# A change to a kernel

A Trainium2 kernel in raw Bass. Each change is traced through the code before it is run; then its result is given, and at the end why.

## The inputs

From the reference program:

~~~python
D_MODEL = 1024
BATCH = 1
SEQ = 256
DEPTH = 2
WINDOWS = (128, 512, 2048)
DILATIONS = (1, 4, 16)
N_GROUPS = 3
HEADS_PER_GROUP = 8
HEAD_DIM = 128
N_ATTN_HEADS = N_GROUPS * HEADS_PER_GROUP
ATTN_OUT_WIDTH = HEADS_PER_GROUP * HEAD_DIM
QKV_WIDTH = N_GROUPS * 3 * HEADS_PER_GROUP * HEAD_DIM
NUM_BUCKETS = 32
MAX_DISTANCE = 2048
LRU_WIDTH = D_MODEL
LRU_BLOCKS = 4
LRU_BLOCK_WIDTH = LRU_WIDTH // LRU_BLOCKS
LRU_CONV_WIDTH = 4
LRU_C = 8.0
D_FF = 3 * D_MODEL
FFN_CONV_WIDTH = 3
RMS_EPS = 1e-6
NEG_INF = -1e30
N_ATTN_LAYERS = (DEPTH + 1) // 2
N_LRU_LAYERS = DEPTH // 2
DEPTH_2 = 1
CTX_LEN = 256
GRID_W = 64
N_HEADS_GDN = 4
N_HEADS_RET = 4
W_GDN = N_HEADS_GDN * HEAD_DIM
W_RET = N_HEADS_RET * HEAD_DIM
MIX_WIDTH = W_GDN + W_RET
IN_COLS = 4 * W_GDN + 4 * N_HEADS_GDN + 4 * W_RET
CONV_K = 5
CHUNK = 64
D_FF_2 = ((8 * D_MODEL + 3 * 256 - 1) // (3 * 256)) * 256
ROPE_THETA = 10000.0
ROPE_SEQ_PAIRS = 16
ROPE_ROW_PAIRS = 24
ROPE_COL_PAIRS = 24
NORM_EPS = 1e-6
def setup_inputs(seed=0):
    out = dict(first_inputs(seed))
    for name, value in second_inputs(seed + 1).items():
        if name != "x":
            out[name + "_2"] = value
    return out
def setup_inputs(seed=0):
    import zlib
    import numpy as np
    out = dict(_drawn_inputs(seed))
    spreads = {}
    factors = {'lru_ga_b': 8.0,
     'lru_gx_b': 8.0,
     'ada_b_2': 3.05,
     'norm_mix_g_2': 3.425,
     'norm_ffn_g_2': 3.069,
     'gdn_a_log_2': 3.271,
     'gdn_norm_g_2': 8.0,
     'ret_norm_g_2': 6.952}
    for name, (base, spread) in spreads.items():
        noise = np.random.default_rng([zlib.crc32(name.encode()), seed]).standard_normal(out[name].shape)
        drawn = base * np.exp(spread * noise) if base else spread * noise
        out[name] = jnp.asarray(drawn.astype(out[name].dtype))
    for name, factor in factors.items():
        out[name] = (out[name] * factor).astype(out[name].dtype)
    return out
~~~

## The kernel

This version passes the check below. Parts that the changes do not touch are left out, as marked.

~~~python
from contextlib import ExitStack
import numpy as np
import concourse.bass as bass
from concourse import mybir
F32 = mybir.dt.float32
F32R = mybir.dt.float32r
ALU = mybir.AluOpType
ACT = mybir.ActivationFunctionType
AX = mybir.AxisListType
P = 128
D = 1024
KT = D // P
TT = 2
S = TT * P
EPS = 1e-6
NS = 3
SLOT = 4096
HD_SCALE = float(P) ** -0.5
GROUPS = 3
HEADS = 8
DILATIONS = (1, 4, 16)
BAND = 128
# ... lines 23 to 28 stand in the diff
FF2 = 2816
FT2 = FF2 // P
H4 = 4
NG = 16
TT2 = 4
BLK = 16
NB = P // BLK
NPARTS, PARTS_AT = 3, 13312
# ... lines 37 to 63 left out
def stream_order():
    ada = [("ada", i, 0) for i in range(12)]
# ... lines 66 to 75 left out
def build_program(nc, A, out):
    ctx = ExitStack()
    with ctx:
# ... lines 79 to 81 left out
        def S_(name):
            if name not in sems:
                sems[name] = ctx.enter_context(nc.semaphore(name))
            return sems[name]
        ring = sb("ring", [P, NS, SLOT])
        x = sb("x", [P, TT, D])
        gains = sb("gains", [P, 2, D])
# ... lines 89 to 95 left out
        small = sb("small", [P, 192])
        smallp = sb("smallp", [P, 64])
# ... lines 98 to 109 left out
        def region(start, *shape):
            n = int(np.prod(shape))
            assert start + n <= ARENA, (start, shape)
            v = arena[:, start:start + n]
            if len(shape) == 1:
                return v
            names = "abcd"[:len(shape)]
            return v.rearrange(f"p ({' '.join(names)}) -> p {' '.join(names)}",
                               **{k: m for k, m in zip(names, shape)})
# ... lines 119 to 124 stand in the diff
        L = [region(9216 + 1152 * b, GROUPS, 384) for b in range(2)]
        PT = region(11520, 9, P)
# ... lines 127 to 150 left out
        class Norm:
            def __init__(self, index, col, src, scaled, dst, gain, shift, ready, banks=(4, 5, 6, 7), split=False):
# ... lines 153 to 172 stand in the diff
                        last = nc.tensor.transpose(o, self.scaled[:, t, k * P:(k + 1) * P], ident)
                        if t == TT - 1 and k % 2:
                            last.then_inc(S_("norm_transposed"), 1)
            def evacuate_parts(self, eng, which):
                for b in range(KT // 2):
                    if which == 0:
                        eng.wait_ge(S_("norm_transposed"), KT // 2 * self.index + b + 1)
                        for k in (2 * b, 2 * b + 1):
                            last = nc.scalar.activation(hparts[:, 0, k, :], ps[:, self.banks[b], (k % 2) * S:(k % 2 + 1) * S], ACT.Identity,
                                                        scale=self.gain(k), bias=self.shift(k) if self.shift else 0.0)
                        last.then_inc(S_("norm_out_scalar"), 1)
                    else:
                        eng.wait_ge(S_("norm_out_scalar"), KT // 2 * self.index + b + 1)
                        for k in (2 * b, 2 * b + 1):
                            src = ps[:, self.banks[b], (k % 2) * S:(k % 2 + 1) * S]
# ... lines 188 to 198 left out
            def evacuate(self, eng, which):
                if self.split:
                    return self.evacuate_parts(eng, which)
                for k in range(KT):
                    if k // 2 % 2 != which:
                        continue
                    eng.wait_ge(S_("norm_transposed"), KT // 2 * self.index + k // 2 + 1)
                    src = ps[:, self.banks[k // 2], (k % 2) * S:(k % 2 + 1) * S]
                    done = S_(("norm_out_scalar", "norm_out_vector")[which])
                    if which == 0:
                        b = self.shift(k) if self.shift else 0.0
                        nc.scalar.activation(self.dst[:, k, :], src, ACT.Identity, scale=self.gain(k), bias=b).then_inc(done, 1)
                    elif self.shift:
                        nc.vector.tensor_scalar(self.dst[:, k, :], src, self.gain(k), self.shift(k), ALU.mult, ALU.add).then_inc(done, 1)
                    else:
                        nc.vector.tensor_scalar(self.dst[:, k, :], src, self.gain(k), None, ALU.mult).then_inc(done, 1)
            def bank_done(self, eng, b):
                eng.wait_ge(S_("norm_out_vector"), KT // 2 * self.index + b + 1)
            def done(self, eng):
                eng.wait_ge(S_("norm_out_scalar"), KT // 2 * (self.index + 1))
                eng.wait_ge(S_("norm_out_vector"), KT // 2 * (self.index + 1))
        def rstd(pool, name, index, col):
# ... lines 221 to 231 stand in the diff
            for n in range(units_split["high"], end):
                chunk, weights, inputs, ready = UNITS[n]
                if n == 0 or UNITS[n - 1][0] != chunk:
                    landed(act, chunk)
                if inputs is not None:
                    ready(act)
                if n >= NPARTS:
                    act.wait_ge(S_("parts_used"), n - NPARTS + 1)
                last = nc.scalar.activation(unit_weights(n, 0, weights), weights, ACT.Copy)
                if inputs is not None:
                    last = nc.scalar.activation(parts[:, n % NPARTS, 0, D:D + S], inputs, ACT.Copy)
                last.then_inc(S_("high_parts"), 1)
            units_split["high"] = max(units_split["high"], end)
        def low_parts(dve, end):
            for n in range(units_split["low"], end):
                _, weights, inputs, _ = UNITS[n]
                dve.wait_ge(S_("high_parts"), n + 1)
                last = nc.vector.tensor_tensor(unit_weights(n, 1, weights), weights, unit_weights(n, 0, weights), ALU.subtract)
                if inputs is not None:
                    last = nc.vector.tensor_tensor(parts[:, n % NPARTS, 1, D:D + S], inputs, parts[:, n % NPARTS, 0, D:D + S], ALU.subtract)
                last.then_inc(S_("low_parts"), 1)
            units_split["low"] = max(units_split["low"], end)
# ... lines 254 to 258 left out
        class SplitUp:
# ... lines 260 to 265 left out
            def upto(self, j):
                return self.first + 4 * (j + 1) + NPARTS
            def done(self, eng, j):
                eng.wait_ge(S_("parts_used"), self.first + 4 * (j + 1))
            def tensor(self, pe, norm):
                for j in range(len(self.chunks)):
                    if j >= 2:
                        self.out_waits(pe, j - 2)
                    for n in range(4):
                        u = self.first + 4 * j + n
                        pe.wait_ge(S_("low_parts"), u + 1)
                        for k in range(KT):
                            if j == 0 and n == 0 and k % 2 == 0:
                                norm.bank_done(pe, k // 2)
                            for w_part, x_part in ((0, 1), (0, 0), (1, 0)):
                                last = nc.tensor.matmul(ps[:, 4 + 2 * (j % 2) + n // 2, (n % 2) * S:(n % 2 + 1) * S],
                                                        parts[:, u % NPARTS, w_part, k * P:(k + 1) * P], hparts[:, x_part, k, :],
                                                        start=k == 0 and x_part == 1, stop=k == KT - 1 and w_part == 1)
                                if n == 3 and k == 0 and x_part == 1:
                                    last.then_inc(S_("chunk_used"), 1)
                        last.then_inc(S_("parts_used"), 1)
        class SplitAttention:
# ... lines 288 to 298 left out
            def at(self, i, n):
                return min(self.first + 4 * i + n, self.end)
            def done(self, eng, i, units):
                eng.wait_ge(S_("parts_used"), self.first + 4 * i + units)
            def tensor(self, pe, i, banks, norm):
                for n in range(4):
                    u = self.first + 4 * i + n
                    pe.wait_ge(S_("low_parts"), u + 1)
                    frees = n == 3
                    if i == 0:
                        norm.bank_done(pe, n)
                    if self.chunks[i][0] == "V":
                        for k in (2 * n, 2 * n + 1):
                            w0 = k % 2 * 512
                            for t in range(TT):
                                for x_part, w_part in ((1, 0), (0, 0), (0, 1)):
                                    last = nc.tensor.matmul(ps[:, banks[t], :], hparts[:, x_part, k, t * P:(t + 1) * P],
                                                            parts[:, u % NPARTS, w_part, w0:w0 + 512],
                                                            start=k == 0 and x_part == 1, stop=k == KT - 1 and w_part == 1)
                                    if frees:
                                        last.then_inc(S_("chunk_used"), 1)
                                        frees = False
                    else:
                        for k in range(KT):
                            for w_part, x_part in ((0, 1), (0, 0), (1, 0)):
                                last = nc.tensor.matmul(ps[:, banks[n // 2], (n % 2) * S:(n % 2 + 1) * S],
                                                        parts[:, u % NPARTS, w_part, k * P:(k + 1) * P], hparts[:, x_part, k, :],
                                                        start=k == 0 and x_part == 1, stop=k == KT - 1 and w_part == 1)
                                if frees:
                                    last.then_inc(S_("chunk_used"), 1)
                                    frees = False
                    last.then_inc(S_("parts_used"), 1)
        class SplitLru:
# ... lines 332 to 337 left out
            def at(self, n):
                return self.first + n
            def done(self, eng, units):
                eng.wait_ge(S_("parts_used"), self.first + units)
            def tensor(self, pe, i, norm=None):
                for n in range(4):
                    u = self.first + 4 * i + n
                    pe.wait_ge(S_("low_parts"), u + 1)
                    for k in range(KT):
                        if norm and n == 0 and k % 2 == 0:
                            norm.bank_done(pe, k // 2)
                        for w_part, x_part in ((0, 1), (0, 0), (1, 0)):
                            last = nc.tensor.matmul(ps[:, 4 + 2 * (i % 2) + n // 2, (n % 2) * S:(n % 2 + 1) * S],
                                                    parts[:, u % NPARTS, w_part, k * P:(k + 1) * P], hparts[:, x_part, k, :],
                                                    start=k == 0 and x_part == 1, stop=k == KT - 1 and w_part == 1)
                            if n == 3 and k == 0 and x_part == 1:
                                last.then_inc(S_("chunk_used"), 1)
                    last.then_inc(S_("parts_used"), 1)
        class SplitProjection:
# ... lines 357 to 362 left out
            def scalar(self, act):
                high_parts(act, self.first + self.tiles)
            def vector(self, dve):
                low_parts(dve, self.first + self.tiles)
# ... lines 367 to 378 left out
            def tensor(self, pe):
                tail = self.tiles - NPARTS
                for kk in range(tail):
                    pe.wait_ge(S_("low_parts"), self.first + kk + 1)
                    self.products(kk, 0, kk % 4 == 3)
                    self.products(kk, 1, False).then_inc(S_("parts_used"), 1)
                for kk in range(tail, self.tiles):
                    pe.wait_ge(S_("low_parts"), self.first + kk + 1)
                    last = self.products(kk, 0, kk % 4 == 3 or kk == self.tiles - 1)
                last.then_inc(S_("first_rows"), 1)
                for kk in range(tail, self.tiles):
                    self.products(kk, 1, False).then_inc(S_("parts_used"), 1)
            def rows_done(self, eng, t):
                if t == 0:
                    eng.wait_ge(S_("first_rows"), self.number + 1)
                else:
                    eng.wait_ge(S_("parts_used"), self.first + self.tiles)
        class Residual:
            def __init__(self, index, col, gain, product, normed=True, gain_ready=None):
                self.index, self.col, self.gain, self.normed, self.gain_ready = index, col, gain, normed, gain_ready
                self.product = product
            def y_ready(self, eng, t):
                if isinstance(self.product, SplitProjection):
                    self.product.rows_done(eng, t)
                elif t == 0:
                    eng.wait_ge(S_("out_y"), 1)
                else:
# ... lines 406 to 441 stand in the diff
        p_mix0 = SplitProjection(0, [("wo", i, 0) for i in range(2)], oT, KT, lambda e, kk: e.wait_ge(S_("oT"), HEADS))
        up_ffn0 = SplitUp([("up", 0, j) for j in range(12)], lambda e, j: e.wait_ge(S_("conv"), j + 1))
        p_ffn0 = SplitProjection(1, [("down", 0, i) for i in range(6)], aT, FT, lambda e, kk: e.wait_ge(S_("aT"), kk // 2 + 1))
        lin1 = SplitLru([("lin", i, 0) for i in range(4)])
        p_mix1 = SplitProjection(2, [("lout", i, 0) for i in range(2)], lT, KT, lambda e, kk: e.wait_ge(S_("lT"), kk // 2 + 1))
        up_ffn1 = SplitUp([("up", 1, j) for j in range(12)], lambda e, j: e.wait_ge(S_("conv"), 12 + j + 1))
# ... lines 448 to 450 left out
        r_mix0 = Residual(0, 2, gains[:, 0, :], p_mix0, gain_ready=gain_ready(0))
        r_ffn0 = Residual(1, 6, gains[:, 1, :], p_ffn0, gain_ready=gain_ready(1))
        r_mix1 = Residual(2, 10, gains[:, 0, :], p_mix1, gain_ready=gain_ready(2))
        r_ffn1 = Residual(3, 14, gains[:, 1, :], p_ffn1, gain_ready=gain_ready(3))
        r_mix2 = Residual(4, 20, gates[:, 0, :], ("wo2", 0, 0), normed=False, gain_ready=lambda e: e.wait_ge(S_("ada_out"), 12))
        r_ffn2 = Residual(5, 24, gates[:, 1, :], p_ffn2, normed=False, gain_ready=lambda e: e.wait_ge(S_("ada_out"), 12))
        n_mix0 = Norm(0, 0, x, xn, hT, lambda k: pcol("mix_pre", k), None, lambda e, t: e.wait_ge(S_("x_in"), 16), split=True)
        n_ffn0 = Norm(1, 4, x, xn, hT, lambda k: pcol("ffn_pre", k), None, r_mix0.x_ready, split=True)
        n_mix1 = Norm(2, 8, x, xn, hT, lambda k: pcol("mix_pre", 8 + k), None, r_ffn0.x_ready, split=True)
        n_ffn1 = Norm(3, 12, x, xn, hT, lambda k: pcol("ffn_pre", 8 + k), None, r_mix1.x_ready, split=True)
# ... lines 461 to 549 left out
        n_ctx = Norm(4, 16, ctxx, ctxx, hT2[:, :, 0:S], lambda k: modc[:, 8 + k:9 + k], lambda k: modT[:, k, 1:2],
                     lambda e, t: (e.wait_ge(S_("ctx_in"), 16), r_ffn1.x_ready(e, t)))
# ... lines 552 to 559 left out
        def _(sp):
# ... lines 561 to 578 left out
            for t in range(TT):
                sp.wait_ge(S_("final"), t + 1)
                sp.dma_start(out[t * P:(t + 1) * P, :], xn[:, t, :]).then_inc(S_("stored"), 16)
            sp.wait_ge(S_("stored"), 16 * TT)
# ... lines 583 to 589 stand in the diff
                    pool.wait_ge(S_("out_gained"), TT * (i - 1))
                pool.dma_start(gains[:, i % 2, :], A["gains"][i:i + 1, :].to_broadcast([P, D])).then_inc(S_("gain"), 16)
                pool.wait_ge(S_("gain"), 16 * (i + 1))
            nc.gpsimd.memset(condT[:, :, :], 0.0).then_inc(S_("cond_zero"), 1)
            n_mix0.pool(pool)
            for i in range(2):
                pool.dma_start(gates[:, i, :], A["ada_gate_b"][i:i + 1, :].to_broadcast([P, D])).then_inc(S_("gate_bias_in"), 16)
            load_gain(0)
            load_gain(1)
            r_mix0.pool(pool)
            n_ffn0.pool(pool)
            load_gain(2)
            r_ffn0.pool(pool)
            n_mix1.pool(pool)
            load_gain(3)
# ... lines 605 to 610 stand in the diff
            pool.wait_ge(S_("lengths"), 1)
            nc.gpsimd.tensor_tensor(rsq[:, 0:24], rsq[:, 0:24], smallp[:, 31:32].to_broadcast([P, 24]), ALU.pow).then_inc(S_("lengths_r"), 1)
            pool.wait_ge(S_("trans_v"), 10)
# ... lines 614 to 626 left out
            def heads_rstd(i, c, n):
                pool.wait_ge(S_("head_var"), i)
                nc.gpsimd.tensor_tensor(small[:, c:c + n], small[:, c:c + n], smallp[:, 31:32].to_broadcast([P, n]), ALU.pow).then_inc(S_("head_rstd"), 1)
# ... lines 630 to 657 left out
        def _(act):
# ... lines 659 to 674 left out
            for kind, a, g in ORDER:
                if kind in "VK":
                    i = CHUNK[(kind, a, g)]
                    for n in range(2):
# ... lines 679 to 685 left out
                        src = ps[:, unit % 3, :]
# ... lines 687 to 690 left out
                        else:
# ... lines 692 to 694 left out
                            if n == 0:
                                dst = dst.rearrange("p (t q) -> p t q", q=P)[:, :, ::-1]
                                src = src.rearrange("p (t q) -> p t q", q=P)
                        nc_a.activation(dst, src, ACT.Copy).then_inc(S_("proj_out"), 1)
# ... lines 699 to 701 left out
                elif kind == "S":
                    act.wait_ge(S_("logits"), a + 1)
                    for t, c in ((1, slice(0, 256)), (0, slice(256, 384))):
                        last = nc_a.activation(L[a % 2][:, :, c], L[a % 2][:, :, c], ACT.Exp, bias=small[:, 80 + t:81 + t],
                                               accum_out=small[:, 82 + t:83 + t])
                        last.then_inc(S_("exps"), 1)
                elif kind == "T":
                    if a:
                        act.wait_ge(S_("head_out"), a)
                    for n, m in ((0, 4), (1, 4), (2, 1)):
                        act.wait_ge(S_("pT"), 3 * a + n + 1)
                        src = ps[:, 6 + n % 2, 0:m * P].rearrange("p (a b) -> p a b", a=m)
                        nc_a.activation(PT[:, 4 * n:4 * n + m, :], src, ACT.Copy).then_inc(S_("pT_out"), 1)
# ... lines 715 to 717 left out
            def gated_ffn(layer, up):
                for j in range(12):
# ... lines 720 to 722 left out
                    for n in range(4):
                        ft = 2 * j + n % 2 + FT * (n // 2)
                        src = ps[:, 4 + 2 * (j % 2) + n // 2, (n % 2) * S:(n % 2 + 1) * S]
                        last = nc_a.activation(u[j % 2][:, n, :], src, ACT.Identity,
                                               scale=pcol("ffn_conv_w", (layer * 3 + 2) * 48 + ft), bias=pcol("ffn_conv_b", layer * 48 + ft))
                    last.then_inc(S_("tap"), 1)
                    high_parts(act, up.upto(j) + 1)
                    act.wait_ge(S_("conv"), 12 * layer + j + 1)
# ... lines 731 to 741 stand in the diff
            act.wait_ge(S_("lam_abs"), 1)
# ... lines 743 to 753 stand in the diff
                lin1.done(act, 2 * i + 2)
                for n in range(2):
                    ft = 2 * i + n
                    nc_a.activation(xc[:, ft, :], ps[:, 4 + i, n * S:(n + 1) * S], ACT.Identity,
                                    scale=pcol("lru_conv_w", 24 + ft), bias=pcol("lru_conv_b", ft)).then_inc(S_("lru_tap"), 1)
            def lru_gates(i):
                act.wait_ge(S_("lgate"), i + 1)
                for n in range(2):
                    ft = 2 * i + n
                    nc_a.activation(tr[:, ft, :], ps[:, 2 * (i % 2), n * S:(n + 1) * S], ACT.Tanh, scale=0.5, bias=small[:, 112 + ft:113 + ft])
                    nc_a.activation(ti[:, ft, :], ps[:, 2 * (i % 2) + 1, n * S:(n + 1) * S], ACT.Tanh, scale=0.5, bias=small[:, 120 + ft:121 + ft]).then_inc(S_("lru_tanh"), 1)
                for n in range(2):
# ... lines 766 to 768 left out
                    nc_a.activation(th[:, ft, :], tr[:, ft, :], ACT.Tanh, scale=small[:, 136 + ft:137 + ft], bias=small[:, 136 + ft:137 + ft]).then_inc(S_("lru_exp"), 1)
# ... lines 770 to 772 left out
            high_parts(act, lin1.at(11))
            lru_gates(0)
            high_parts(act, lin1.at(12))
            lru_gates(1)
            high_parts(act, lin1.at(15))
            lru_gates(2)
            high_parts(act, lin1.at(16))
            lru_gates(3)
            for i in range(4):
                b2 = slice(2 * i, 2 * i + 2)
                act.wait_ge(S_("lru_sq"), i + 1)
                nc_a.activation(mu[:, b2, :], mu[:, b2, :], ACT.Sqrt).then_inc(S_("lru_mult"), 1)
            for i in range(4):
# ... lines 786 to 801 stand in the diff
            act.dma_start(wab[:, :, :], A["wab"]).then_inc(S_("wab_in"), 16)
            act.dma_start(normg2[:, :, :], A["normg2"].unsqueeze(0).to_broadcast([P, 2, P])).then_inc(S_("normg2_in"), 16)
# ... lines 804 to 810 left out
            def conv_taps(n):
# ... lines 812 to 818 left out
                nc_a.activation(cu[n % 2][:, 0:w], ps[:, n % 8, 0:w], ACT.Identity, scale=hw2[:, 2 * 12 + n:2 * 12 + n + 1]).then_inc(S_("qkv_tap"), 1)
# ... lines 820 to 827 left out
            for n, (what, t) in enumerate(TOKU):
                unit_done(act, n)
                src = ps[:, (12 + n) % 8, :]
                if what in ("z", "rg"):
                    dst = (zt if what == "z" else rgt)[:, t - TT, :]
                    nc_a.activation(dst, src, ACT.Tanh, scale=0.5).then_inc(S_("tok_act"), 1)
                elif what == "rv":
                    nc_a.activation(rv[:, t, :, :].rearrange("p a b -> p (a b)"), src, ACT.Copy).then_inc(S_("tok_act"), 1)
            act.wait_ge(S_("ab"), 1)
            act.wait_ge(S_("headv_in"), 16)
            nc_a.activation(beta[:, :, :], AB[:, :, 8:16], ACT.Tanh, scale=0.5).then_inc(S_("beta_tanh"), 1)
# ... lines 839 to 843 left out
            nc_a.activation(sqk[:, 1024:3072], kT.rearrange("p a b -> p (a b)"), ACT.Square).then_inc(S_("qk_sq"), 1)
# ... lines 845 to 929 left out
        def _(dve):
# ... lines 931 to 946 left out
            def ada_out(i):
                dve.wait_ge(S_("ada_t"), i + 1)
                if i // 2 in (2, 5):
                    dve.wait_ge(S_("gate_bias_in"), 32)
                    gg = gates[:, (i // 2) // 3, (i % 2) * 512:(i % 2 + 1) * 512]
                    v.tensor_tensor(gg, gg, ps[:, turn_bank(i), :], ALU.add).then_inc(S_("ada_out"), 1)
                else:
                    v.tensor_tensor(modT[:, 4 * i:4 * i + 4, :], ps[:, turn_bank(i), 0:8].rearrange("p (a b) -> p a b", a=4),
                                    pcol("ada_b", 4 * i, 4).unsqueeze(2).to_broadcast([P, 4, 2]), ALU.add).then_inc(S_("ada_out"), 1)
            for kind, h, g in ORDER:
# ... lines 957 to 961 left out
                elif kind == "S":
# ... lines 963 to 973 left out
                    v.tensor_reduce(small[:, 80:81], Lh[:, :, 256:384], AX.XY, ALU.max, negate=True).then_inc(S_("logits"), 1)
# ... lines 975 to 977 left out
                    v.tensor_scalar(Lh[:, :, 256:384], Lh[:, :, 256:384], small[:, 84:85], None, ALU.mult).then_inc(S_("probs"), 1)
            def gated_ffn(layer, up):
                for j in range(12):
                    dve.wait_ge(S_("tap"), 12 * layer + j + 1)
                    for tap, sh in ((1, 1), (0, 2)):
                        for n in range(4):
                            ft = 2 * j + n % 2 + FT * (n // 2)
                            src = ps[:, 4 + 2 * (j % 2) + n // 2, (n % 2) * S:(n % 2 + 1) * S - sh]
# ... lines 986 to 990 left out
                    low_parts(dve, up.upto(j) + 1)
                    dve.wait_ge(S_("gelu"), 12 * layer + j + 1)
                    v.tensor_tensor(aT[:, 2 * j:2 * j + 2, :], gl[j % 2][:, :, :], u[j % 2][:, 2:4, :], ALU.mult).then_inc(S_("aT"), 1)
                    low_parts(dve, up.upto(j + 1))
            def log1p_exp_neg(e, w, w2, acc, n):
                link(v.tensor_scalar(w, e, 2.0, None, ALU.add))
# ... lines 997 to 999 left out
                link(v.tensor_scalar(acc, w2, 2.0 / 15, 2.0 / 13, ALU.mult, ALU.add))
                for c in (11, 9, 7, 5, 3, 1):
                    link(v.tensor_tensor(acc, acc, w2, ALU.mult))
                    link(v.tensor_scalar(acc, acc, 2.0 / c, None, ALU.add))
# ... lines 1004 to 1015 stand in the diff
            lam = pcol("lam", 0, 8)
            link(v.tensor_scalar(tmpc[:, 0:8], lam, -1.0, None, ALU.mult))
# ... lines 1018 to 1021 left out
            link(v.tensor_tensor(tmpc[:, 0:8], tmpc[:, 0:8], tmpc[:, 24:32], ALU.subtract))
            v.tensor_scalar(small[:, 128:136], tmpc[:, 0:8], 4.0, None, ALU.mult)
# ... lines 1024 to 1035 stand in the diff
                    for n in range(2):
                        ft = 2 * i + n
                        dst = xc[:, ft, sh:S]
                        src = ps[:, 4 + i, n * S:(n + 1) * S - sh]
                        last = v.scalar_tensor_tensor(dst, src, pcol("lru_conv_w", (3 - sh) * 8 + ft), dst, ALU.mult, ALU.add)
# ... lines 1041 to 1043 left out
            def lru_in(i):
                b2 = slice(2 * i, 2 * i + 2)
                dve.wait_ge(S_("lru_exp"), 2 * i + 2)
                link(v.tensor_tensor(mu[:, b2, :], av[:, b2, :], av[:, b2, :], ALU.mult))
                last = v.scalar_tensor_tensor(mu[:, b2, :], mu[:, b2, :], 1.0, th[:, b2, :], ALU.add, ALU.mult)
# ... lines 1049 to 1059 left out
            low_parts(dve, lin1.at(16))
            lru_in(3)
            for i in range(4):
                b2 = slice(2 * i, 2 * i + 2)
                dve.wait_ge(S_("lru_mult"), i + 1)
                link(v.scalar_tensor_tensor(ti[:, b2, :], ti[:, b2, :], 0.5, mu[:, b2, :], ALU.mult, ALU.mult))
                for ft in (2 * i, 2 * i + 1):
                    last = v.tensor_tensor_scan(th[:, ft, :], av[:, ft, :], ti[:, ft, :], 0.0, ALU.mult, ALU.add)
                link(last)
                dve.wait_ge(S_("lru_gelu"), i + 1)
                v.tensor_tensor(lT[:, b2, :], th[:, b2, :], gb[:, b2, :], ALU.mult).then_inc(S_("lT"), 1)
# ... lines 1071 to 1082 stand in the diff
            r_ffn1.vector(dve)
            n_ctx.vector_scale(dve)
            for i in range(9, 12):
                ada_out(i)
            for at, name, blk, which in ((0, "mix_g2", 8, 0), (8, "mix_g2", 8, 1), (16, "ffn_g2", 32, 0)):
                v.scalar_tensor_tensor(modc[:, at:at + 8], modT[:, blk:blk + 8, which:which + 1].rearrange("p a b -> p (a b)"),
                                       1.0, pcol(name, 0, 8), ALU.add, ALU.mult).then_inc(S_("modc"), 1)
# ... lines 1090 to 1093 left out
            n_lat.vector_scale(dve)
            n_lat.evacuate(dve, 1)
            for n in range(12):
# ... lines 1097 to 1113 left out
                v.scalar_tensor_tensor(dst, ct[n % 2][:, 0:w], 1.0, cu[n % 2][:, 0:w], ALU.add, ALU.mult).then_inc(S_("qkv_silu"), 1)
            dve.wait_ge(S_("rope_in"), 16)
            for n, (what, t) in enumerate(TOKU):
                src = ps[:, (12 + n) % 8, :]
                s3 = src.rearrange("p (h d) -> p h d", h=H4)
                if what in ("z", "rg"):
                    dst = (zt if what == "z" else rgt)[:, t - TT, :]
                    dve.wait_ge(S_("tok_act"), TOKA[n] + 1)
                    v.scalar_tensor_tensor(dst, dst, 1.0, src, ALU.add, ALU.mult).then_inc(S_("tok_v"), 1)
                elif what in ("rq", "rk"):
# ... lines 1124 to 1129 left out
                    v.tensor_tensor(dst, dst, tmpr[:, :, :], ALU.add).then_inc(S_("tok_v"), 1)
# ... lines 1131 to 1224 left out
            def expand(step, d):
                t = TILE_OF[d][step]
                rows = inverse_rows[:, d, H4 * t:H4 * (t + 1), :].unsqueeze(2).to_broadcast([P, H4, NB, BLK])
# ... lines 1228 to 1324 left out
            for i, t in enumerate((1, 0)):
                dve.wait_ge(S_("head_sq"), 8 + 4 * (i + 1))
                c = 144 + 4 * t
                v.tensor_scalar(small[:, c + 16:c + 20], small[:, c:c + 4], 1.0 / P, EPS, ALU.mult, ALU.add).then_inc(S_("head_var"), 1)
# ... lines 1329 to 1337 left out
            n_ffn2.vector_scale(dve)
            low_parts(dve, up_ffn2.upto(-1))
            n_ffn2.evacuate(dve, 1)
            low_parts(dve, up_ffn2.upto(0))
            for j in range(11):
# ... lines 1343 to 1345 left out
                link(v.scalar_tensor_tensor(glj, glj, 1.0, g_, ALU.add, ALU.mult))
                v.scalar_tensor_tensor(aT[:, 2 * j:2 * j + 2, :].rearrange("p a b -> p (a b)"), glj, 0.5, u_, ALU.mult, ALU.mult).then_inc(S_("aT2"), 1)
# ... lines 1348 to 1354 stand in the diff
        @block.tensor
        def _(pe):
# ... lines 1357 to 1362 left out
            def ada(i):
                w = landed(pe, ("ada", i, 0)).rearrange("p (k n) -> p k n", k=KT)
                pe.wait_ge(S_("cond"), 1)
                if i >= 2:
                    pe.wait_ge(S_("ada_row_out"), i - 1)
                for k in range(KT):
                    c = 32 * (k % 4)
                    last = nc.tensor.matmul(ps[c:c + 32, ada_bank(i), :], condT[:, k, :], w[:, k, :],
                                            start=k < 4, stop=k >= 4)
                last.then_inc(S_("chunk_used"), 1)
            def ada_turn(i):
                pe.wait_ge(S_("ada_row_out"), i + 1)
                if i:
                    pe.wait_ge(S_("ada_out"), i)
                o = turn_bank(i)
                if i // 2 in (2, 5):
                    last = mm(ps[:, o, :], sel[:, 0:P], row[:, i % 2, :], True, True)
                else:
                    for m in range(4):
                        last = mm(ps[:, o, 2 * m:2 * m + 2], row[:, i % 2, m * P:(m + 1) * P], sel[:, P:P + 2], True, True)
                last.then_inc(S_("ada_t"), 1)
# ... lines 1384 to 1431 left out
            def heads_projection(i):
                first, final = i == 1, i == 0
                w = landed(pe, ("wo2", i, 0)).rearrange("p (k n) -> p k n", k=H4)
                for t in range(TT):
                    for n in range(2):
                        for h in range(H4):
                            last = mm(ps[:, 2 * t + n, :], yT[:, H4 * i + h, t * P:(t + 1) * P], w[:, h, n * 512:(n + 1) * 512],
                                      first and h == 0, final and h == H4 - 1)
# ... lines 1440 to 1442 left out
            def ada_group(first, end):
                for i in range(first, end):
                    ada(i)
# ... lines 1446 to 1462 stand in the diff
                    pe.wait_ge(S_("lru_tanh"), 2 * (i - 1))
                for which in range(2):
# ... lines 1465 to 1469 left out
            lin1.tensor(pe, 0, n_mix1)
            lin1.tensor(pe, 1)
# ... lines 1472 to 1475 left out
            lin1.tensor(pe, 2)
            lru_gate(2, lgw)
            lru_gate(3, lgw)
# ... lines 1479 to 1488 stand in the diff
            n_ctx.done(pe)
            n_lat.tensor(pe)
# ... lines 1491 to 1534 left out
            for n, (what, t) in enumerate(TRANS):
                if n >= 8:
                    trans_out(pe, n - 8)
                src = {"v": vT, "kn": kT, "qn": qT}.get(what)
# ... lines 1539 to 1693 left out
def weight_stream(i):
# ... lines 1695 to 1698 left out
    for c, (kind, a, b) in enumerate(STREAM):
        if kind == "V":
            at = ((b * 3 + 2) * HEADS + 4 * a) * P
# ... lines 1702 to 1795 left out
    out = nc.dram_tensor("out_x", (S, D), F32, kind="ExternalOutput").ap()
# ... lines 1797 to 1799 left out
~~~

## The check

Each version is built for the chip and then run in the instruction-level simulator with its race detector on. The run must end, and the outputs must be finite and agree with the reference within bounds. A version can fail by a data race, a semaphore race, a deadlock, NaN or inf, wrong values, a read of memory that it has not written, or a refusal by the build. The simulator fills memory that was never written with NaN and refuses most reads of bytes that still belong to an earlier tile. The race detector takes semaphore waits and drains, with what follows from them, as order. Queue order serves between TensorE's matmuls and transposes, except in the row-tile case below; on another engine it does not order a compute instruction's write after an earlier compute instruction's read, whatever the distance. It also counts as data races, when nothing orders them, two engines on one PSUM bank and 32-partition quadrant, reads included; two matmuls from different row tiles of one tiling mode into one bank and quadrant; and two Pool instructions in which different Q7 cores both read or both write the same 16 partitions, the cores being counted from each operand's start partition. A wait on an engine's compute instruction covers its earlier compute instructions. Most reads of SBUF or PSUM bytes last written under another tensor's name are refused, padding included.

## Change 1, to the kernel above

~~~diff
--- before.py
+++ after.py
@@ -23,6 +23,7 @@
 BUCKETS = 32
 MAX_DISTANCE = 2048
 NEG = -1e30
+ROOT_D = float(D) ** 0.5
 WLEN = 384
 FF = 3 * D
 FT = FF // P
@@ -119,6 +120,7 @@
         def pcol(name, i=0, n=1):
             return par[:, PC[name] + i:PC[name] + i + n]
         xn = region(0, TT, D)
+        squares = region(2048, TT, D)
         hT = region(2048, KT, S)
         QKb = [region(3072 * b, GROUPS, 4, S) for b in range(2)]
         V = region(6144, TT, GROUPS, 4, P)
@@ -153,20 +155,25 @@
                 self.split = split
                 self.index, self.col, self.src, self.scaled, self.dst = index, col, src, scaled, dst
                 self.gain, self.shift, self.ready, self.banks = gain, shift, ready, banks
+            def square(self, act, t):
+                self.ready(act, t)
+                nc.scalar.activation(squares[:, t, :], self.src[:, t, :], ACT.Square,
+                                     accum_out=small[:, self.col + t:self.col + t + 1]).then_inc(S_("norm_squared"), 1)
+            def scale(self, dve, t):
+                c = slice(self.col + t, self.col + t + 1)
+                dve.wait_ge(S_("norm_rstd"), TT * self.index + t + 1)
+                nc.vector.tensor_scalar(self.scaled[:, t, :], self.src[:, t, :],
+                                        smallp[:, c], ROOT_D, ALU.mult, ALU.mult).then_inc(S_("norm_scaled"), 1)
+            def pool(self, pool):
+                rstd(pool, "norm", self.index, self.col)
             def scalar_square(self, act):
                 for t in range(TT):
-                    self.ready(act, t)
-                    nc.scalar.activation(xn[:, t, :], self.src[:, t, :], ACT.Square,
-                                         accum_out=small[:, self.col + t:self.col + t + 1]).then_inc(S_("norm_squared"), 1)
-            def pool(self, pool):
-                rstd(pool, "norm", self.index, self.col)
+                    self.square(act, t)
             def vector_scale(self, dve):
                 for t in range(TT):
-                    dve.wait_ge(S_("norm_rstd"), TT * self.index + t + 1)
-                    nc.vector.tensor_scalar(self.scaled[:, t, :], self.src[:, t, :],
-                                            smallp[:, self.col + t:self.col + t + 1], None, ALU.mult).then_inc(S_("norm_scaled"), 1)
-            def tensor(self, pe):
-                for t in range(TT):
+                    self.scale(dve, t)
+            def tensor(self, pe, rows=range(TT)):
+                for t in rows:
                     pe.wait_ge(S_("norm_scaled"), TT * self.index + t + 1)
                     for k in range(KT):
                         o = ps[:, self.banks[k // 2], (k % 2) * S + t * P:(k % 2) * S + (t + 1) * P]
@@ -221,11 +228,7 @@
             for t in range(TT):
                 pool.wait_ge(S_(name + "_squared"), TT * index + t + 1)
                 c = slice(col + t, col + t + 1)
-                nc.gpsimd.tensor_scalar(smallp[:, 32 + col + t:33 + col + t], small[:, c], 1.0 / D, EPS, ALU.mult, ALU.add).then_inc(S_("pool_step"), 1)
-                pool_steps[0] += 1
-                pool.wait_ge(S_("pool_step"), pool_steps[0])
-                nc.gpsimd.tensor_tensor(smallp[:, c], smallp[:, 32 + col + t:33 + col + t], smallp[:, 31:32], ALU.pow).then_inc(S_(name + "_rstd"), 1)
-        pool_steps = [0]
+                nc.gpsimd.tensor_scalar(smallp[:, c], small[:, c], D * EPS, -0.5, ALU.add, ALU.pow).then_inc(S_(name + "_rstd"), 1)
         UNITS = []
         units_split = {"high": 0, "low": 0}
         def high_parts(act, end):
@@ -406,36 +409,44 @@
                     chunk_done(eng, self.product)
             def y(self, t):
                 return ps[:, 2 * t:2 * t + 2, :]
-            def scalar(self, act):
-                if not self.normed:
-                    return
+            def square(self, act, t):
+                self.y_ready(act, t)
+                nc.scalar.activation(squares[:, t, :].rearrange("p (a b) -> p a b", a=2), self.y(t), ACT.Square,
+                                     accum_out=small[:, self.col + t:self.col + t + 1]).then_inc(S_("out_squared"), 1)
+            def gained(self, dve, t):
+                if t == 0:
+                    self.gain_ready(dve)
+                self.y_ready(dve, t)
+                g = self.gain.rearrange("p (a b) -> p a b", a=2)
+                tmp = xn[:, t, :].rearrange("p (a b) -> p a b", a=2)
+                if self.normed:
+                    last = nc.vector.scalar_tensor_tensor(tmp, self.y(t), ROOT_D, g, ALU.mult, ALU.mult)
+                else:
+                    last = nc.vector.tensor_tensor(tmp, self.y(t), g, ALU.mult)
+                last.then_inc(S_("out_gained"), 1)
+            def add(self, dve, t):
+                if self.normed:
+                    c = slice(self.col + t, self.col + t + 1)
+                    dve.wait_ge(S_("out_rstd"), TT * self.index + t + 1)
+                dve.wait_ge(S_("out_gained"), TT * self.index + t + 1)
+                if self.normed:
+                    last = nc.vector.scalar_tensor_tensor(x[:, t, :], xn[:, t, :], smallp[:, c], x[:, t, :], ALU.mult, ALU.add)
+                else:
+                    last = nc.vector.tensor_tensor(x[:, t, :], x[:, t, :], xn[:, t, :], ALU.add)
+                last.then_inc(S_("out_x"), 1)
+            def pool(self, pool):
+                rstd(pool, "out", self.index, self.col)
+            def vector(self, dve):
                 for t in range(TT):
-                    self.y_ready(act, t)
-                    nc.scalar.activation(xn[:, t, :].rearrange("p (a b) -> p a b", a=2), self.y(t), ACT.Square,
-                                         accum_out=small[:, self.col + t:self.col + t + 1]).then_inc(S_("out_squared"), 1)
-            def pool(self, pool):
-                if self.normed:
-                    rstd(pool, "out", self.index, self.col)
-            def vector(self, dve):
-                self.gain_ready(dve)
-                g = self.gain.rearrange("p (a b) -> p a b", a=2)
-                for t in range(TT):
-                    tmp = xn[:, t, :].rearrange("p (a b) -> p a b", a=2)
-                    if self.normed:
-                        dve.wait_ge(S_("out_rstd"), TT * self.index + t + 1)
-                        nc.vector.scalar_tensor_tensor(tmp, self.y(t), smallp[:, self.col + t:self.col + t + 1], g, ALU.mult, ALU.mult).then_inc(S_("out_gained"), 1)
-                    else:
-                        self.y_ready(dve, t)
-                        nc.vector.tensor_tensor(tmp, self.y(t), g, ALU.mult).then_inc(S_("out_gained"), 1)
-                    dve.wait_ge(S_("out_gained"), TT * self.index + t + 1)
-                    nc.vector.tensor_tensor(x[:, t, :], x[:, t, :], xn[:, t, :], ALU.add).then_inc(S_("out_x"), 1)
+                    self.gained(dve, t)
+                    self.add(dve, t)
             def x_ready(self, eng, t):
                 eng.wait_ge(S_("out_x"), TT * self.index + t + 1)
         ADA_EARLY = 4
         def ada_bank(i):
-            return i % 2 if i < ADA_EARLY else 5 + i % 2
+            return i % 2
         def turn_bank(i):
-            return 2 if i < ADA_EARLY else 7
+            return 2
         def gain_ready(i):
             return lambda dve: dve.wait_ge(S_("gain"), 16 * (i + 1))
         qkv0 = SplitAttention([c for c in attention_order() if c[0] in "VK"])
@@ -583,7 +594,6 @@
         @block.gpsimd
         def _(pool):
             nc.gpsimd.memset(smallp[:, 31:32], -0.5).then_inc(S_("pool_step"), 1)
-            pool_steps[0] += 1
             pool.wait_ge(S_("pool_step"), 1)
             def load_gain(i):
                 if i >= 2:
@@ -605,6 +615,7 @@
             r_mix1.pool(pool)
             n_ffn1.pool(pool)
             load_gain(4)
+            nc.gpsimd.tensor_scalar(gains[:, 0, :], gains[:, 0, :], ROOT_D, None, ALU.mult).then_inc(S_("gain_scaled"), 1)
             r_ffn1.pool(pool)
             n_ctx.pool(pool)
             n_lat.pool(pool)
@@ -731,11 +742,14 @@
                     nc_a.activation(gl[j % 2][:, :, :], u[j % 2][:, 0:2, :], ACT.Gelu_apprx_tanh).then_inc(S_("gelu"), 1)
                     high_parts(act, up.upto(j + 1))
             p_mix0.scalar(act)
-            r_mix0.scalar(act)
+            r_mix0.square(act, 0)
+            high_parts(act, up_ffn0.first + 2)
+            r_mix0.square(act, 1)
+            n_ffn0.square(act, 0)
+            n_ffn0.square(act, 1)
             for i in range(4, 5):
                 ada_rows(i)
-            n_ffn0.scalar_square(act)
-            high_parts(act, up_ffn0.upto(-1))
+            high_parts(act, up_ffn0.first + NPARTS)
             n_ffn0.evacuate(act, 0)
             high_parts(act, up_ffn0.upto(0))
             act.dma_start(lgw[:, :, :, :, :], A["gate_w"]).then_inc(S_("gate_w_in"), 16)
@@ -743,11 +757,13 @@
             nc_a.activation(tmpc[:, 0:8], tmpc[:, 0:8], ACT.Exp).then_inc(S_("lam_exp"), 1)
             gated_ffn(0, up_ffn0)
             p_ffn0.scalar(act)
-            r_ffn0.scalar(act)
+            r_ffn0.square(act, 0)
+            r_ffn0.square(act, 1)
+            n_mix1.square(act, 0)
+            n_mix1.square(act, 1)
             for i in range(5, 7):
                 ada_rows(i)
-            n_mix1.scalar_square(act)
-            high_parts(act, lin1.at(NPARTS))
+            high_parts(act, lin1.first + NPARTS)
             n_mix1.evacuate(act, 0)
             act.wait_ge(S_("lru_consts"), 1)
             def lru_taps(i):
@@ -786,16 +802,19 @@
                 lin1.done(act, 8 + 2 * i + 2)
                 nc_a.activation(gb[:, 2 * i:2 * i + 2, :].rearrange("p a b -> p (a b)"), ps[:, 4 + i, :], ACT.Gelu_apprx_tanh).then_inc(S_("lru_gelu"), 1)
             p_mix1.scalar(act)
-            r_mix1.scalar(act)
+            r_mix1.square(act, 0)
+            r_mix1.square(act, 1)
+            n_ffn1.square(act, 0)
+            n_ffn1.square(act, 1)
             for i in range(7, 9):
                 ada_rows(i)
-            n_ffn1.scalar_square(act)
-            high_parts(act, up_ffn1.upto(-1))
+            high_parts(act, up_ffn1.first + NPARTS)
             n_ffn1.evacuate(act, 0)
             high_parts(act, up_ffn1.upto(0))
             gated_ffn(1, up_ffn1)
             p_ffn1.scalar(act)
-            r_ffn1.scalar(act)
+            r_ffn1.square(act, 0)
+            r_ffn1.square(act, 1)
             act.dma_start(ctxx[:, :, :], A["ctx"].rearrange("(t p) d -> p t d", p=P)).then_inc(S_("ctx_in"), 16)
             act.dma_start(rope[:, :, :, :], A["rope"]).then_inc(S_("rope_in"), 16)
             act.dma_start(lvl[:, :, :], A["cst"][:, 6:, :]).then_inc(S_("lvl_in"), 16)
@@ -1004,12 +1023,17 @@
                 link(v.tensor_tensor(acc, acc, w, ALU.mult))
             ada_out(ADA_EARLY - 1)
             p_mix0.vector(dve)
-            r_mix0.vector(dve)
-            for i in range(4, 5):
-                ada_out(i)
-            n_ffn0.vector_scale(dve)
-            low_parts(dve, up_ffn0.upto(-1))
+            r_mix0.gained(dve, 0)
+            r_mix0.add(dve, 0)
+            low_parts(dve, up_ffn0.first + 1)
+            r_mix0.gained(dve, 1)
+            r_mix0.add(dve, 1)
+            n_ffn0.scale(dve, 0)
+            n_ffn0.scale(dve, 1)
+            ada_out(4)
+            low_parts(dve, up_ffn0.first + 2)
             n_ffn0.evacuate(dve, 1)
+            low_parts(dve, up_ffn0.first + NPARTS)
             low_parts(dve, up_ffn0.upto(0))
             dve.wait_ge(S_("par_in"), 16)
             v.tensor_scalar(small[:, 112:128], pcol("ga_b", 0, 16), 0.5, None, ALU.mult)
@@ -1024,12 +1048,17 @@
             v.tensor_scalar(small[:, 136:144], tmpc[:, 0:8], -4.0, None, ALU.mult).then_inc(S_("lru_consts"), 1)
             gated_ffn(0, up_ffn0)
             p_ffn0.vector(dve)
-            r_ffn0.vector(dve)
-            for i in range(5, 7):
-                ada_out(i)
-            n_mix1.vector_scale(dve)
-            low_parts(dve, lin1.at(NPARTS))
+            r_ffn0.gained(dve, 0)
+            r_ffn0.add(dve, 0)
+            r_ffn0.gained(dve, 1)
+            r_ffn0.add(dve, 1)
+            n_mix1.scale(dve, 0)
+            ada_out(5)
+            n_mix1.scale(dve, 1)
+            ada_out(6)
+            low_parts(dve, lin1.first + 1)
             n_mix1.evacuate(dve, 1)
+            low_parts(dve, lin1.first + NPARTS)
             def lru_conv(i):
                 dve.wait_ge(S_("lru_tap"), 2 * i + 2)
                 for sh in (1, 2, 3):
@@ -1071,12 +1100,17 @@
                 if i:
                     low_parts(dve, p_mix1.first + 2 * i)
             p_mix1.vector(dve)
-            r_mix1.vector(dve)
-            for i in range(7, 9):
-                ada_out(i)
-            n_ffn1.vector_scale(dve)
-            low_parts(dve, up_ffn1.upto(-1))
+            r_mix1.gained(dve, 0)
+            r_mix1.add(dve, 0)
+            r_mix1.gained(dve, 1)
+            r_mix1.add(dve, 1)
+            n_ffn1.scale(dve, 0)
+            ada_out(7)
+            n_ffn1.scale(dve, 1)
+            ada_out(8)
+            low_parts(dve, up_ffn1.first + 1)
             n_ffn1.evacuate(dve, 1)
+            low_parts(dve, up_ffn1.first + NPARTS)
             low_parts(dve, up_ffn1.upto(0))
             gated_ffn(1, up_ffn1)
             p_ffn1.vector(dve)
@@ -1348,7 +1382,7 @@
                 low_parts(dve, up_ffn2.upto(j + 1))
             p_ffn2.vector(dve)
             r_ffn2.vector(dve)
-            dve.wait_ge(S_("gain"), 16 * 5)
+            dve.wait_ge(S_("gain_scaled"), 1)
             for t in range(TT):
                 dve.wait_ge(S_("last_rstd"), t + 1)
                 v.scalar_tensor_tensor(xn[:, t, :], x[:, t, :], smallp[:, 26 + t:27 + t], gains[:, 0, :], ALU.mult, ALU.mult).then_inc(S_("final"), 1)
@@ -1446,17 +1480,25 @@
                     if i > first:
                         ada_turn(i - 1)
                 ada_turn(end - 1)
+            def beside_norm(first, end, residual, norm):
+                pe.wait_ge(S_("out_gained"), TT * residual.index + 1)
+                ada(first)
+                pe.wait_ge(S_("out_gained"), TT * residual.index + 2)
+                for i in range(first + 1, end):
+                    ada(i)
+                    ada_turn(i - 1)
+                norm.tensor(pe, [0])
+                ada_turn(end - 1)
+                norm.tensor(pe, [1])
                 pe.wait_ge(S_("ada_out"), end)
             ada_turn(ADA_EARLY - 1)
             pe.wait_ge(S_("ada_out"), ADA_EARLY)
             pe.wait_ge(S_("oT"), HEADS)
             p_mix0.tensor(pe)
-            ada_group(4, 5)
-            n_ffn0.tensor(pe)
+            beside_norm(4, 5, r_mix0, n_ffn0)
             up_ffn0.tensor(pe, n_ffn0)
             p_ffn0.tensor(pe)
-            ada_group(5, 7)
-            n_mix1.tensor(pe)
+            beside_norm(5, 7, r_ffn0, n_mix1)
             def lru_gate(i, w):
                 pe.wait_ge(S_("lru_xc"), i + 1)
                 if i >= 2:
@@ -1479,10 +1521,10 @@
             pe.wait_ge(S_("lru_xc"), 4)
             lin1.tensor(pe, 3)
             p_mix1.tensor(pe)
-            ada_group(7, 9)
-            n_ffn1.tensor(pe)
+            beside_norm(7, 9, r_mix1, n_ffn1)
             up_ffn1.tensor(pe, n_ffn1)
             p_ffn1.tensor(pe)
+            pe.wait_ge(S_("out_gained"), TT * r_ffn1.index + 2)
             ada_group(9, 12)
             pe.wait_ge(S_("modc"), 3)
             n_ctx.tensor(pe)
~~~

### Trace

1. Hunks in order.
   - `ROOT_D = 32.0` is added.
   - `squares = region(2048, TT, D)` covers arena words 2048 to 4095, the same words as `hT`.
   - `Norm` gains `square`/`scale` per row; Square now writes `squares`, and scaling multiplies by `smallp` and `ROOT_D`. `tensor` takes `rows`.
   - `rstd` becomes one Pool `tensor_scalar` (add, pow), and `pool_steps` goes.
   - `Residual` splits into `square` (ScalarE), `gained` and `add` (VectorE). `gained` no longer waits on `out_rstd`.
   - `ada_bank` is always `i % 2`, and `turn_bank` is always 2.
   - Pool scales `gains[:, 0, :]` with semaphore `gain_scaled`.
   - ScalarE and VectorE sequences around the norms are reordered.
   - PE gets `beside_norm` and a wait on `out_gained` before `ada_group(9, 12)`.

2. Arithmetic of `rstd`. The old value was (sum/D + EPS)^-0.5. The new one is (sum + D*EPS)^-0.5, which is the old divided by sqrt(1024) = 32. `scale` multiplies by 32. In `Residual`, `gained` gives y*32*g and `add` multiplies by `smallp` and adds x, so the product is the old one. The last norm takes `smallp[:, 26 + t:27 + t]` with `gains[:, 0, :]` scaled by 32, guarded by `gain_scaled`. The values balance.

3. The Pool gain multiply. `load_gain(4)` waits `out_gained` >= 6 (r_mix1, index 2, the last user of slot 0 before it), then `gain` >= 80. The in-place multiply is after the DMA landed, and r_ffn1 reads slot 1. The final read waits `gain_scaled`. Closed. The operands are SBUF with immediate scalars, so Pool touches no PSUM.

4. `squares` against earlier readers. At r_mix0, ScalarE waits `first_rows` >= 1. PE raises that after waiting `low_parts` up to `self.first + kk + 1` for kk = 7, so both splitting engines have read all of `oT` by then. The same holds for `aT` (24 tiles) and `lT` (8 tiles). With `split=True` `n_mix0`, `n_ffn0`, `n_mix1` and `n_ffn1` put their results in `hparts`, not `hT`. Where `ctxx` and `hT2` lie is left out, so nothing is concluded for `n_ctx`.

5. `xn` reuse on VectorE. `add(0)` reads `xn[:, 0, :]`, and `n_ffn0.scale(0)` writes it later on the same queue. Queue order would not cover that. The chain is `out_x` to ScalarE `x_ready`, Square, `norm_squared`, Pool, `norm_rstd`, then the `scale` wait. That orders the write after the read.

6. The removed wait in `Residual.vector`. Formerly VectorE read `self.y(t)` only after `dve.wait_ge(S_("out_rstd"), TT * self.index + t + 1)`. That wait followed Pool's wait on `out_squared`, so ScalarE's read of the same banks had finished. Now:
   - ScalarE: `self.y_ready(act, t)`, then Square reading `self.y(t)`.
   - VectorE: `self.gain_ready(dve)`, `self.y_ready(dve, t)`, then `scalar_tensor_tensor(tmp, self.y(t), ROOT_D, g, ...)`.

   For r_mix0, t = 0, `y` is `ps[:, 0:2, :]`, banks 0 and 1, all 128 partitions. Both engines wait `first_rows` >= 1. Is there anything else between them? `gain_ready(0)` is `gain` >= 16, raised by a Pool-issued DMA long before. Just before it on VectorE, `p_mix0.vector` waits `high_parts` for units of the projection, which ScalarE raises ahead of the Square. None of these covers the Square, and `gained` raises `out_gained`, which ScalarE's `square` does not wait on. Neither direction is ordered.

7. Does that pair count? Both are reads. The Trainium skill's PSUM page says ScalarE and VectorE on one bank and quadrant at once is a collision, reads against reads included, and that the readers mostly get wrong data. The check's detector counts two engines on one bank and quadrant, reads included. The ordinary schedule makes it real: both engines are released by the same `first_rows` increment. The finding stands at r_mix0, t = 0.

8. Row t = 1 for the same residual. ScalarE goes through `high_parts(act, up_ffn0.first + 2)` and then `r_mix0.square(act, 1)` after `parts_used`. VectorE does `add(dve, 0)`, which waits `out_rstd` >= 1 and so orders only Square of t = 0. `low_parts(dve, up_ffn0.first + 1)` waits a `high_parts` raised before Square of t = 1. Then `gained(dve, 1)` reads banks 2 and 3, again unordered with that Square. r_ffn0, r_mix1 and r_ffn1 repeat the pattern.

9. PE against ScalarE. `beside_norm(4, 5, r_mix0, n_ffn0)` waits `out_gained` >= 1 and then `ada(4)` writes `ps[c:c + 32, 0, :]`. `out_gained` says VectorE is done with bank 0 but says nothing of ScalarE's Square there, since step 6 found no edge. So a PE write may meet ScalarE's read too. For r_ffn0, `ada(5)` writes bank 1 after `out_gained` >= 3, and `ada(6)` bank 0, with the same gap. `ada_turn(5)` needs `ada_row_out` >= 6, and ScalarE's `ada_rows(5)` follows its Squares, so bank 2 is protected.

10. Deadlock look, r_mix0.
    - ScalarE's extra `high_parts` reaches unit first + 1 and waits `parts_used` >= first - 1. PE supplies it in the closing `products(kk, 1, False)` loop without waiting on ScalarE.
    - VectorE `low_parts(first + 1)` needs `high_parts` first + 1, issued before `square(act, 1)`.
    - PE `norm.tensor(pe, [0])` needs `norm_scaled`, VectorE's `scale(0)` needs `norm_rstd`, and that needs ScalarE's norm square after `out_x`.
    - VectorE's `ada_out(4)` then needs `ada_t` >= 5, given by `ada_turn(4)` after row 0, without needing VectorE again.

    The chain ends.

11. Deadlock look, r_ffn0. VectorE: `scale(0)`, `ada_out(5)`, `scale(1)`, `ada_out(6)`. PE: `ada(5)`, `ada(6)`, `ada_turn(5)`, transposes of row 0, `ada_turn(6)` waiting `ada_out` >= 6, transposes of row 1. `ada_out(5)` needs only `ada_turn(5)` and `scale(0)`, so the order is consistent. 7 to 9 has the same shape.

12. Weighing. The arithmetic, the gain scaling and the semaphore counts hold, and the run should reach r_mix0. There ScalarE's Square and VectorE's gain product read banks 0 and 1 with no order, because the `out_rstd` wait moved behind the PSUM read. The missing edge holds on every schedule and is met first; the PE write of `ada(4)` into bank 0 is a second such race. The forecast is a data race reported as a PSUM bank conflict between ScalarE and VectorE.

Verdict before the run: it fails with a data race (chance of passing: 4 in 100).

### Result

The version was refused by the build.

~~~text
AssertionError: tensor_scalar on nc.gpsimd: op0=add and op1=pow must each be one of bypass, add, subtract, mult, max, min, is_equal, is_gt, is_ge, is_le, is_lt, the Pool engine's TENSOR_SCALAR op set (neuron-cc: NCC_IXCG966 "Instruction engine check failed (Pool)"; a bit-vector op pair is a Vector-engine-only form there, NCC_IBIR766). not_equal and the bit-vector ops run on nc.vector.tensor_scalar; divide, pow, mod and abs_max on neither engine's tensor_scalar
  line 594, in build_program: @block.gpsimd
  line 604, in _: n_mix0.pool(pool)
  line 168, in pool: rstd(pool, "norm", self.index, self.col)
  line 231, in rstd: nc.gpsimd.tensor_scalar(smallp[:, c], small[:, c], D * EPS, -0.5, ALU.add, ALU.pow).then_inc(S_(name + "_rstd"), 1)
~~~

## Trying a fix

The build refuses op1=pow in a Pool `tensor_scalar`; only the listed operations may stand there. Line 231 is the change's new `rstd` body, which pairs `ALU.add` with `ALU.pow`; lines 594, 604 and 168 lead there through `n_mix0.pool`. The old body took `ALU.pow` in `tensor_tensor` against `smallp[:, 31:32]`, which holds -0.5. A repair can take the add into scratch, a wait or an explicit drain, then that power. Keeping `D * EPS` keeps the factors `ROOT_D` balanced. The scratch wait needs a count that starts at 1, after the memset's increment. The helper serves every `rstd` caller. Behind the refusal stands the race of steps 6 to 9; `gained` therefore also waits for `out_squared`, which covers all four normed residuals and still lets the gain product precede `out_rstd`.

~~~diff
--- before.py
+++ after.py
@@ -229,5 +229,9 @@
                 pool.wait_ge(S_(name + "_squared"), TT * index + t + 1)
                 c = slice(col + t, col + t + 1)
-                nc.gpsimd.tensor_scalar(smallp[:, c], small[:, c], D * EPS, -0.5, ALU.add, ALU.pow).then_inc(S_(name + "_rstd"), 1)
+                nc.gpsimd.tensor_scalar(smallp[:, 32 + col + t:33 + col + t], small[:, c], D * EPS, None, ALU.add).then_inc(S_("pool_step"), 1)
+                pool_steps[0] += 1
+                pool.wait_ge(S_("pool_step"), pool_steps[0])
+                nc.gpsimd.tensor_tensor(smallp[:, c], smallp[:, 32 + col + t:33 + col + t], smallp[:, 31:32], ALU.pow).then_inc(S_(name + "_rstd"), 1)
+        pool_steps = [1]
         UNITS = []
         units_split = {"high": 0, "low": 0}
@@ -418,4 +422,6 @@
                     self.gain_ready(dve)
                 self.y_ready(dve, t)
+                if self.normed:
+                    dve.wait_ge(S_("out_squared"), TT * self.index + t + 1)
                 g = self.gain.rearrange("p (a b) -> p a b", a=2)
                 tmp = xn[:, t, :].rearrange("p (a b) -> p a b", a=2)
~~~

Pool now uses only forms of the passing kernel, and its count matches the semaphore. The `out_squared` wait puts each Square before VectorE's read, and through `out_gained` before PE's `ada` writes. ScalarE raises it without needing the `out_gained` it releases, so no cycle arises. The remaining risk is `squares`, which overlays `hT`: tensors whose placement is left out, such as `lgw`, `ctxx` or `hT2`, may share those words. A pass is somewhat more likely than not. Chance of passing: 62 in 100.

The patched version failed with a data race.

~~~text
RaceCondition: Single-core race (core 0)
WRITE(arena) without proper synchronization with prior op WRITE(arena) which is Activation instruction #642, but this WRITE is only synchronized with Activation instructions through #640.
Prior Instruction I-1564 : ACT Activation wait:S[norm_transposed]>=17 out=[dt.float32@arena_set+2560:[[33280, 128], [1, 256]]] in=[dt.float32@ps_set+2304:[[4096, 128], [1, 256]], dt.float32@modT_set+3:[[96, 128], [1, 1]], dt.float32@small_set+105:[[192, 128], [1, 1]], 0] func=ActivationFunctionType.Identity  update:S[norm_out_scalar]++1
Current Instruction I-1570 : ACT Activation wait:S[out_x]>=7 out=[dt.float32@arena_set+2048:[[33280, 128], [1, 1024]], dt.float32@small_set+18:[[192, 128], [1, 1]]] in=[dt.float32@x_set:[[2048, 128], [1, 1024]], 0, 1, 0] func=ActivationFunctionType.Square  update:S[norm_squared]++1
~~~

### A second try, on top of the first

The first try's faults are gone: the build accepts `rstd`, and a Square waiting for `out_x` >= 7, r_ffn1's first row, is reached. Another fault, hidden before, now shows. In I-1564, `norm_transposed` >= 17 is 4*4+1, so the writer is `n_ctx`; `modT_set+3` means k = 1. Its `hT2` columns start at arena word 2560. I-1570 is a norm Square, likely `n_lat`'s, writing words 2048 to 3071 through `squares`. It waits only for `out_x`, so it is unordered with that output and would overwrite it. The change's `squares` destination in `Norm.square` set this off; formerly it was `xn`. A wait would keep the overwrite, so the destination is moved here. `xn` row t is free once `add` raised `out_x`; only `Residual.square`, beside `gained`, needs `squares`.

~~~diff
--- before.py
+++ after.py
@@ -158,5 +158,5 @@
             def square(self, act, t):
                 self.ready(act, t)
-                nc.scalar.activation(squares[:, t, :], self.src[:, t, :], ACT.Square,
+                nc.scalar.activation(xn[:, t, :], self.src[:, t, :], ACT.Square,
                                      accum_out=small[:, self.col + t:self.col + t + 1]).then_inc(S_("norm_squared"), 1)
             def scale(self, dve, t):
~~~

Norm Squares no longer touch `hT2`. For a norm after a residual, `out_x` follows `add`'s read of the same `xn` row, and `scale` overwrites that row only after `norm_rstd`. `gained` of row 1 touches another row. No semaphore count or space total changes. What remains is code after `n_lat` that has not run, and a tensor with a left-out place that a residual's Square may silently overwrite, such as `lgw`. Both seem less likely than a pass. Chance of passing: 82 in 100.

The patched version passed the check.

The run confirms the three edits together, though not on a chip; the `out_squared` wait was not tried alone. They cure the faults, giving up the one-instruction `rstd`, the norms' use of `squares` and any overlap of Square and `gained` on one row. "only forms of the passing kernel" is not shown: no printed Pool line there has `None` as second scalar, and lines are left out. "needs `squares`" is false: `out_squared` now puts `gained` after Square. That the Square is `n_lat`'s was inferred, as the lines that make `n_lat` and issue its Square are left out.

## Why change 1 failed

The rule comes from the build: an ALU op is legal only if the set of that engine's instruction form has it, and a power is in neither Pool's nor VectorE's `tensor_scalar` set. Before the change the lines were protected because `rstd` kept the power in `tensor_tensor`. Operands, memory and semaphores play no part in the refusal.

The second fault follows another rule: scratch laid over a region must stay off words whose contents are still wanted, and two writes to the same words need an order. `Norm.square` wrote `xn` before, so it stayed off the `hT2` columns that `n_ctx` had filled. An order between the two writes alone would leave those columns overwritten. That they are read afterwards rests on lines left out.

On a chip. The build refuses this version, so no program exists and nothing reaches a chip.

The trace in hindsight. Step 2 fell short, although its algebra holds: it closed with "The values balance" without asking whether Pool's `tensor_scalar` takes `pow`. Step 3 checked operands only for the gain multiply. The removed lines gave the warning: they kept `pow` in a `tensor_tensor` with a memset column of -0.5, at the price of an extra instruction and wait.

Step 4 said that nothing was concluded for `n_ctx`, and then no later step asked what a norm's Square into `squares` could overwrite. The warning was printed: `n_ctx` is made without `split=True` and puts its results in `hT2`, while the change moved the Square of every `Norm` from `xn`.

Steps 6 to 8 named a race on PSUM banks between ScalarE's Square and VectorE's `gained`. No run met it, because the build ended first and the first try already added the wait. By the printed code it is sound, as is step 9's PE write for `ada(4)` into bank 0 and `ada(5)` into bank 1.

Step 9 is false for `ada(6)`: it comes after `out_gained` >= 4, which `gained(dve, 1)` raises after `add(dve, 0)` has waited `out_rstd` >= 3. That wait covers the Square of t = 0, so bank 0 is protected there. In the patched version `out_gained`, on which PE waits, follows the Square in every case. Step 12 was wrong to rank the race first, as a refusal by the build precedes any run.

To carry over. When a change moves an ALU op into another instruction form, check it against the set of that form on that engine: `pow` in Pool's `tensor_tensor` does not make it legal in `tensor_scalar`. Do this before tracing races, because the build refuses first. When a change moves scratch to another region, check every caller against what lives there.
